# A change to a kernel

A Trainium2 kernel in raw Bass. Each change is traced through the code before it is run; then its result is given, and at the end why.

## The inputs

From the reference program:

~~~python
D_MODEL = 1024
BATCH = 1
SEQ = 256
DEPTH = 2
D_MIX = 2 * D_MODEL
SSD_WIDTH = D_MIX // 2
SSD_HEAD_DIM = 64
SSD_HEADS = SSD_WIDTH // SSD_HEAD_DIM
SSD_GROUPS = 2
SSD_STATE = 64
SSD_CONV = 4
SSD_CHUNK = 128
D_XBC = SSD_WIDTH + 2 * SSD_GROUPS * SSD_STATE
D_SSD_IN = SSD_WIDTH + D_XBC + SSD_HEADS
MLSTM_WIDTH = D_MIX // 4
MLSTM_HEAD_DIM = 128
MLSTM_HEADS = MLSTM_WIDTH // MLSTM_HEAD_DIM
MLSTM_CONV = 4
MLSTM_CHUNK = 128
D_MLSTM_IN = 2 * MLSTM_WIDTH + 2 * MLSTM_HEADS
RWKV_WIDTH = D_MIX // 4
RWKV_HEAD_DIM = 64
RWKV_HEADS = RWKV_WIDTH // RWKV_HEAD_DIM
RWKV_DECAY_RANK = 64
RWKV_AAA_RANK = 64
RWKV_GATE_RANK = 128
D_RWKV_IN = 3 * RWKV_WIDTH + RWKV_DECAY_RANK + RWKV_AAA_RANK + RWKV_GATE_RANK
D_IN = D_SSD_IN + D_MLSTM_IN + D_RWKV_IN
D_FF = 2816
FFN_HALF = 0.5
EPS = 1e-6
RWKV_GN_EPS = 64e-5
_first_inputs = first_inputs
_narrow_inputs = first_inputs
CTX_LEN = 256
GRID_W = 64
N_MIXERS = 2
FFN_DIM = 2816
N_FOURIER_GROUPS = 4
RET_HEADS = 4
N_MOD = 9
def setup_inputs(seed=0):
    out = dict(first_inputs(seed))
    for name, value in second_inputs(seed + 1).items():
        if name != "x":
            out[name + "_2"] = value
    return out
def setup_inputs(seed=0):
    import zlib
    import numpy as np
    out = dict(_drawn_inputs(seed))
    spreads = {}
    factors = {'ctx_2': 7.327,
     'c_ctx_2': 6.366,
     'ada_b_2': 8.0,
     'norm_g_2': 8.0,
     'final_g_2': 7.871,
     'four_b_2': 64.0,
     'ret_decay_2': 7.111}
    for name, (base, spread) in spreads.items():
        noise = np.random.default_rng([zlib.crc32(name.encode()), seed]).standard_normal(out[name].shape)
        drawn = base * np.exp(spread * noise) if base else spread * noise
        out[name] = jnp.asarray(drawn.astype(out[name].dtype))
    for name, factor in factors.items():
        out[name] = (out[name] * factor).astype(out[name].dtype)
    return out
~~~

## The kernel

This version passes the check below. Parts that the changes do not touch are left out, as marked.

~~~python
from contextlib import ExitStack
import numpy as np
import concourse.bass as bass
from concourse import mybir
F32 = mybir.dt.float32
F32R = mybir.dt.float32r
ALU = mybir.AluOpType
ACT = mybir.ActivationFunctionType
AX = mybir.AxisListType.X
P = 128
DECAY = float(np.exp(-0.5))
COLS1 = [("n1", 8), ("nm", 8), ("n2", 8), ("cw", 56), ("cb", 14), ("sn", 8), ("mn", 4), ("mu", 14),
         ("w0", 4), ("a0", 4), ("kk", 4), ("ka", 4), ("rk", 4), ("lw", 4), ("lb", 4)]
NCOL1 = sum(n for _, n in COLS1)
NCOLS = 2 * NCOL1 + 2 * 24 + 2 * 72 + 32
MASKS = ["ident", "tri", "ones", "negT", "neg", "bones", "l2", "l2t", "l4", "l8", "l16", "l32", "l64", "i2"]
RAW = 8
ROWS = 27648
END = 229248
LINE = 128
ALL = slice(None)
class Line:
    def __init__(self, sem):
        self.sem, self.n, self.at, self.counting = sem, 0, {}, True
class Part:
    def __init__(self, line, who):
        self.line, self.who = line, who
    def mark(self, *key):
        line = self.line
        line.n += 1
# ... lines 31 to 39 left out
    def __init__(self, sem, count=1):
# ... lines 41 to 50 left out
        self.eng, self.chained, self.seen, self.before = eng or Counting(), chained, {}, None
# ... lines 52 to 60 left out
        return self.eng
    def mark(self, part, *key):
        inc = part.mark(*key)
        self.before = part.line.sem, part.line.n
        return inc
def mm(p, o, l, r, start=True, stop=True):
    return p().matmul(o, l, r, start=start, stop=stop, skip_group_check=True)
def mm3(p, o, wh, wl, xh, xl, start, stop):
    mm(p, o, wh, xh, start, False)
    mm(p, o, wh, xl, False, False)
    return mm(p, o, wl, xh, False, stop)
def bc(a, n):
    return a.unsqueeze(1).broadcast_to([a.shape[0], n, a.shape[1]])
def bl(a, n):
    return a.unsqueeze(2).broadcast_to([a.shape[0], a.shape[1], n])
def v256(b):
    return b[:, :].rearrange("p (a b) -> p a b", b=256)
def v128(b):
    return b[:, :].rearrange("p (a b) -> p a b", b=128)
def v64(b):
    return b[:, :].rearrange("p (a b) -> p a b", b=64)
def half(c):
    return slice((c % 2) * 256, (c % 2) * 256 + 256)
class Map:
    def __init__(self, nc, at, over=""):
        self.nc, self.at, self.name = nc, at, over
    def take(self, name, *shape, dt=F32):
        t = self.nc.alloc_sbuf_tensor_at(self.name + name, [P, *shape], dt, offset=self.at)
        self.at += (4 * int(np.prod(shape)) + 31) // 32 * 32
        assert self.at <= END
        return t[tuple(ALL for _ in range(len(shape) + 1))]
    def over(self, name):
        return Map(self.nc, self.at, self.name + name)
    def split(self, name, *shape):
        return self.take(name + "_h", *shape, dt=F32R), self.take(name + "_l", *shape, dt=F32R)
class Core:
    def __init__(self, nc, A, ctx):
        self.nc, self.A, self.ctx = nc, A, ctx
        self.lines, self.stages, self.order, self.opening = {}, {}, [], {}
        m = Map(nc, (nc.sbuf_base + LINE - 1) // LINE * LINE)
        at = [m.at + 8192 * i for i in range(5)] + [END - 8192 * (2 + i) for i in range(RAW - 5)]
        m.at = at[4] + 8192
        self.raw = [Map(nc, at[i]).take(f"raw{i}", 2048) for i in range(RAW)]
        self.far = at[3]
        self.lo = [Map(nc, at[i]).take(f"lo{i}", 2048, dt=F32R) for i in range(RAW)]
# ... lines 106 to 118 left out
        m.at = (m.at + LINE) // 256 * 256 + LINE
        self.free, self.end = m.at, END
        self.hi.append(Map(nc, m.at).take("hi2", 2048, dt=F32R))
# ... lines 122 to 132 left out
        self.xa = [self.xt[:, t, :] for t in range(2)]
        self.ring = [Loads(self.sem(f"ring{i}")) for i in range(RAW)]
        self.wac, self.wdv = Part(self.line("w", "hi"), 0), Part(self.line("w", "lo"), 0)
    def sem(self, name):
        return self.ctx.enter_context(self.nc.semaphore("s_" + name))
    def line(self, kind, engine):
        key = f"{kind}_{engine}"
        if key not in self.lines:
            self.lines[key] = Line(self.sem(key))
        return self.lines[key]
    def at(self, offset, name, *shape):
        return Map(self.nc, self.free + offset).take(name, *shape)
    def split(self, offset, name, *shape):
        return Map(self.nc, self.free + offset).split(name, *shape)
    def area(self, his=2):
        return Map(self.nc, self.free + (8192 if his == 3 else 0))
    def col(self, l, name, i=0, n=1):
        at = l * NCOL1
        for nm, w in COLS1:
            if nm == name:
                break
            at += w
        return self.cols[:, at + i:at + i + n]
    def plan(self):
        phase, used, turn, count = {}, [], {}, [0] * RAW
        self.tiles, self.weights, self.phase = [], [], []
        places = 5
        for pos, name in enumerate(self.order):
# ... lines 161 to 180 left out
        for pos, name in enumerate(self.order):
            ends[name, self.phase[pos]] = pos
        first = 0
        for w, (s, n, r, width, pos) in enumerate(self.weights):
            if n == 0 and s.spare is not None:
                self.hi.append(s.spare)
                self.hislot.append((len(self.hi) - 1, None))
                self.early[next(i for i, n in enumerate(used) if n + 4 > w)].append(w)
# ... lines 189 to 200 left out
            if before is not None:
                t, _, _, _, free = self.weights[before]
                if self.phase[free] >= t.phases - t.tail:
                    free = ends[t.key, t.phases - 1]
                    if t is not s and free > first:
                        first = max(first, ends[s.key, 0])
                first = max(first, free)
                assert free < pos
                if free == first:
# ... lines 210 to 216 left out
        _, _, _, _, i, count, _ = self.tiles[r]
# ... lines 218 to 229 left out
        before = self.hislot[w][1]
# ... lines 231 to 240 left out
        for src, width, s, _, i, _, before in self.tiles:
# ... lines 242 to 252 left out
    def run(self, name, e, split=None):
        going = {}
        for pos, which in enumerate(self.order):
# ... lines 256 to 258 left out
            for w in self.early[pos] if split else ():
                split(e, w)
            next(going[which], None)
            for w in self.late[pos] if split else ():
                split(e, w)
class Stage:
    phases, his, places, since, tail, spare, his_first, near, hold = 1, 0, 0, (), 1, None, 0, 5, {}
    def __init__(self, K, kind, who, after=()):
        self.K, self.after, self.tiles, self.mine, self.last_of = K, after, {}, [], {}
# ... lines 268 to 283 left out
class Setup(Stage):
# ... lines 285 to 290 left out
        K, A = self.K, self.K.A
# ... lines 292 to 301 left out
        K, A = self.K, self.K.A
# ... lines 303 to 311 left out
    def vector(self, v):
        v().memset(self.K.st[:, 500:501], -0.5).then_inc(*v.mark(self.dv, "half"))
# ... lines 314 to 317 left out
    def gpsimd(self, g):
        g.wait_ge(*self.dv["half"])
# ... lines 320 to 334 left out
        K = self.K
# ... lines 336 to 350 left out
class Norm(Stage):
    idle = None
    def __init__(self, K, who, before, rows, hs, xs, o, scale, bias=None, mod=None, turn=None):
        super().__init__(K, "norm", who)
        self.before, self.rows, self.hs, self.scale, self.bias, self.mod = before, rows, hs, scale, bias, mod
        self.xs, self.o = xs, o
        n = len(rows)
        self.turn, self.phases = turn or list(range(n)), n + 1
        self.pairs = [[(c, 0), (c + 1, 0)] for c in range(0, 8, 2)] if n == 2 else [[(c, 0), (c, 1)] for c in range(8)]
# ... lines 360 to 363 left out
        at = 2 * (j % 4) if len(self.rows) == 2 else 2 + 2 * (j % 3)
# ... lines 365 to 371 left out
    def tensor(self, p):
        K = self.K
# ... lines 374 to 379 left out
        p.wait_ge(*self.dv["xs", self.turn[-1]])
        for j, pair in enumerate(self.pairs):
            for m, (c, s) in enumerate(pair):
# ... lines 383 to 385 left out
                for t in range(2):
                    p.wait_ge(*(self.dv if c < 4 else self.ac)["xs", 2 * s + t])
                    x = p().transpose(b[:, t * 128:(t + 1) * 128], self.xs[:, 2 * s + t, c * 128:(c + 1) * 128], K.ident)
                x.then_inc(*p.mark(self.pe, "tr", j, m))
        yield
    def scalar(self, a):
        halves = [slice(0, 512), slice(512, 1024)]
        for i, t in enumerate(self.turn):
            for h, c in enumerate(halves):
                for s in self.before:
                    s.row(a, t, h)
                a().activation(self.xs[:, t, c], self.rows[t][:, c], ACT.Square, scale=1.0 / 32,
# ... lines 398 to 404 left out
        for j, pair in enumerate(self.pairs):
# ... lines 406 to 416 left out
            a().activation(self.hs[0][self.part(j)], self.out(j), ACT.Copy).then_inc(*a.mark(self.ac, "hi", j))
        yield
    def scaled_act(self, a, t):
        a.wait_ge(*self.po["r", t])
        a().activation(self.xs[:, t, 512:1024], self.rows[t][:, 512:1024], ACT.Copy,
                       scale=self.r[:, t:t + 1]).then_inc(*a.mark(self.ac, "xs", t))
    def scaled_dve(self, v, t):
        v.wait_ge(*self.po["r", t])
        v().tensor_scalar(self.xs[:, t, 0:512], self.rows[t][:, 0:512], self.r[:, t:t + 1], None,
                          ALU.mult).then_inc(*v.mark(self.dv, "xs", t))
    def vector(self, v):
        for i, t in enumerate(self.turn):
# ... lines 429 to 437 left out
        for j, pair in enumerate(self.pairs):
# ... lines 439 to 451 left out
        K, at = self.K, 8 * (3 * j + 1)
# ... lines 453 to 455 left out
    def low(self, v, j):
        v.wait_ge(*self.ac["hi", j])
        v().tensor_tensor(self.hs[1][self.part(j)], self.out(j), self.hs[0][self.part(j)].bitcast(F32),
# ... lines 459 to 474 left out
        K = self.K
# ... lines 476 to 490 left out
        K = self.K
# ... lines 492 to 511 left out
class Gated:
    def __init__(self, gates, rows, rot):
        self.gates, self.rows, self.rot = gates, rows, rot
    def vector(self, v, s, k, t, h, bank):
        c = slice(h * 512, (h + 1) * 512)
        o = self.rot[:, h, :]
        self.gates.done(v)
        v().tensor_tensor(o, bank[:, :], self.gates.gb[:, t // 2, c], ALU.mult).then_inc(*v.mark(s.dv, "out", k, t, h))
# ... lines 520 to 523 left out
class Half:
    gates = None
# ... lines 526 to 536 left out
class Ffn(Stage):
    def __init__(self, K, who, norm, finish, gu, down, parts, nt, rot, hf):
        super().__init__(K, "ffn", who)
        self.norm, self.finish, self.parts, self.nt = norm, finish, parts, nt
        self.his, self.places = (3, 8) if nt == 2 else (2, 7)
        self.rot, self.hf, self.tail, self.loads = rot, hf, nt, ()
        ph, j, n = 0, 0, 0
        self.groups, self.hold = [], {}
        for k, count in enumerate(parts):
# ... lines 546 to 558 left out
            if k < len(parts) - 1:
                self.hold[n], ph = ph, ph + nt - 1
        self.phases = ph + nt - 1
    def pair(self, k, j):
        ps = self.K.ps
        if self.nt == 2:
            return ps[j % 3][:, 0:256], ps[j % 3][:, 256:512]
        at = 4 * (k % 2) + 2 * (j % 2)
        return ps[at][:, :], ps[at + 1][:, :]
    def back(self, k, t, h):
        if self.nt == 2:
# ... lines 570 to 573 left out
    def tensor(self, p):
        K, nt, N, hs, hf = self.K, self.nt, 128 * self.nt, self.norm.hs, self.hf
        self.enter(p)
        n, J = 0, 0
        for k, count in enumerate(self.parts):
            for j in range(count):
                wh, wl = (w.rearrange("p (k h n) -> p k h n", k=8, h=2) for w in self.ready(p, n))
                if nt == 2 and J >= 3:
                    p.wait_ge(*self.dv["mul", J - 3])
                if nt == 4 and j >= 2:
                    p.wait_ge(*self.dv["mul", J - 2])
                elif nt == 4 and k:
                    p.wait_ge(*self.dv["out", k - 1, j, 1])
                for h, o in enumerate(self.pair(k, J)):
                    for c in range(8):
                        if J == 0:
                            self.norm.ready(p, c)
                        x = mm3(p, o, wh[:, c, h, :], wl[:, c, h, :], hs[0][:, c, 0:N], hs[1][:, c, 0:N], c == 0, c == 7)
                x.then_inc(*p.mark(self.pe, "tile", n))
                n, J = n + 1, J + 1
                yield
            if nt == 4 and k:
                p.wait_ge(*self.dv["out", k - 1, 3, 1])
            if k == 0 and self.finish.gates:
                p.wait_ge(*self.finish.gates.rows.ac["row"])
            for group in self.groups[k]:
                parts = [(i, c) for i in group for c in range(min(2, count - 2 * i))]
                ends = group == self.groups[k][-1]
                if ends:
                    order = [(a, t) for t in range(nt) for a in parts]
                else:
                    order = [(a, t) for a in parts for t in range(nt)]
                for at, ((i, chunk), t) in enumerate(order):
                    wh, wl = (w.rearrange("p (c n) -> p c n", n=1024)[:, chunk, :] for w in self.ready(p, n + i - group[0]))
                    j = 2 * i + chunk
                    p.wait_ge(*self.dv["lo", J - count + j])
                    if j == 0 and nt == 4 and t >= 2:
                        p.wait_ge(*self.dv["mul", J + t - 4])
                    rows = slice(t * 128, (t + 1) * 128)
                    for h in range(2):
                        c = slice(h * 512, (h + 1) * 512)
                        x = mm3(p, self.back(k, t, h)[:, :], hf[0][:, j, rows], hf[1][:, j, rows], wh[:, c], wl[:, c],
# ... lines 616 to 620 left out
                    if ends and (i, chunk) == parts[-1] and t < nt - 1:
# ... lines 622 to 624 left out
    def backed(self, k, t, h):
        n = sum(self.parts[:k + 1]) + sum((c + 1) // 2 for c in self.parts[:k + 1]) - 1
        return self.pe["tile", n] if (t, h) == (self.nt - 1, 1) else self.pe["back", k, t, h]
    def scalar(self, a):
        N = 128 * self.nt
# ... lines 630 to 633 left out
        for k, count in enumerate(self.parts):
            for j in range(count):
                s = self.rot[:, J % 3, :]
# ... lines 637 to 642 left out
                if k:
                    a.wait_ge(*self.backed(k - 1, self.nt - 1, 1))
                a().activation(self.hf[0][:, j, 0:N], s, ACT.Copy).then_inc(*a.mark(self.ac, "hi", J))
# ... lines 646 to 648 left out
            for g in self.groups[k]:
                for _ in range(self.nt if g == self.groups[k][-1] else 1):
# ... lines 651 to 654 left out
    def vector(self, v):
        N = 128 * self.nt
        self.enter(v)
        J = 0
        for k, count in enumerate(self.parts):
            for j in range(count):
                s = self.rot[:, J % 3, :]
# ... lines 662 to 665 left out
                v().tensor_tensor(self.hf[1][:, j, 0:N], s, self.hf[0][:, j, 0:N].bitcast(F32),
# ... lines 667 to 669 left out
            for g in self.groups[k]:
                if g == self.groups[k][-1]:
                    for t in range(self.nt):
# ... lines 673 to 675 left out
                        if t < self.nt - 1:
                            yield
                yield
class RowNorm(Stage):
    phases = 2
    def __init__(self, K, who, before, gain, junk, src, result=None, ctx=None):
        super().__init__(K, "rows", who)
        self.before, self.gain, self.junk, self.src, self.result, self.ctx = before, gain, junk, src, result, ctx
# ... lines 684 to 692 left out
    def scalar(self, a):
        K = self.K
        for t in range(2):
            for h in range(2):
# ... lines 697 to 699 left out
                a().activation(self.junk[:, t, c], K.xa[t][:, c], ACT.Square, scale=1.0 / 32,
# ... lines 701 to 708 left out
    def vector(self, v):
        K = self.K
        v.wait_ge(*self.loaded.all)
        for t in range(2):
# ... lines 713 to 717 left out
            for h in range(2):
                c = slice(512 * h, 512 * h + 512)
                v().scalar_tensor_tensor(out=K.xa[t][:, c], in0=K.xa[t][:, c], scalar=r, in1=self.gain[:, c], op0=ALU.mult,
                                         op1=ALU.mult).then_inc(*v.mark(self.dv, "x", t, h))
            yield
    def store(self, sp):
        o = self.result.rearrange("o (t p) d -> t p (o d)", p=P)
        for t in range(2):
            for h in range(2):
                c = slice(512 * h, 512 * h + 512)
                sp.wait_ge(*self.dv["x", t, h])
                sp().dma_start(o[t][:, c], self.K.xa[t][:, c]).then_inc(*self.stored.mark())
        sp.wait_ge(*self.stored.all)
class Mixer:
    def __init__(self, K, l):
# ... lines 733 to 737 left out
        assert m.at == K.free + 10240
        self.hx = m.split(who + "hx", 8, 256)
        self.gl = m.take(who + "gl", 256)
        assert m.at == K.free + ROWS
        far = Map(K.nc, K.far)
# ... lines 743 to 746 left out
        self.ys = out.split("ys", 16, 256)
# ... lines 748 to 766 left out
        self.Xt = Map(K.nc, first).take(who + "Xt", 2, 1024)
        self.zt = Map(K.nc, first + 8192).take(who + "zt", 2, 1024)
        self.sw = Map(K.nc, first + 16384).take(who + "sw", 3, 4, 128)
        self.ot = Map(K.nc, first + 24576).take(who + "ot", 2, 512)
        rest = Map(K.nc, first + 28672).over(who + "rest")
# ... lines 772 to 780 left out
        xt, zt = (Map(K.nc, first + i).split(who + f"ys{i}", 4, 256) for i in (0, 8192))
# ... lines 782 to 784 left out
def project_t(s, p, hx, norm, q, n, bank):
    wh, wl = (w.rearrange("p (k n) -> p k n", k=8) for w in s.ready(p, n))
    for m in range(2):
        for k in range(8):
            norm.ready(p, k)
            c = slice(m * 128, (m + 1) * 128)
            x = mm3(p, bank[:, m * 256:(m + 1) * 256], wh[:, k, c], wl[:, k, c], hx[0][:, k, :], hx[1][:, k, :],
# ... lines 792 to 797 left out
        self.l, self.M, self.norm = l, M, norm
# ... lines 799 to 810 left out
        A, l, small = self.K.A, self.l, self.M.small
# ... lines 812 to 816 left out
        K = self.K
# ... lines 818 to 829 left out
        K, us = self.K, self.M.us
# ... lines 831 to 841 left out
class Prep(Stage):
# ... lines 843 to 852 left out
    def tensor(self, p):
        K, M, ps = self.K, self.M, self.K.ps
        t1, A, D = M.t[1], self.ac, self.dv
# ... lines 856 to 858 left out
        for j, name in enumerate(("w", "a")):
            rows = slice(64 * j, 64 * j + 64)
            for c in range(4):
                mm(p, ps[2 * j + c // 2][:, half(c)], M.small[rows, c * 128:(c + 1) * 128],
# ... lines 863 to 872 left out
        for c in range(4):
            mm(p, ps[c // 2][:, half(c)], M.spread[0:8, c, :], M.t[2][0:8, 0, :]).then_inc(*p.mark(self.pe, "rn", c))
# ... lines 875 to 877 left out
        for c in range(4):
            mm(p, ps[2 + c // 2][:, half(c)], K.bones, M.t[3][:, c, :]).then_inc(*p.mark(self.pe, "rk", c))
        yield
        p.wait_ge(*D["kkn", 1])
        for q, name in enumerate(("v", "KR0", "abe", "k")):
# ... lines 883 to 905 left out
    def scalar(self, a):
        K, M, l, ps = self.K, self.M, self.l, self.K.ps
# ... lines 908 to 914 left out
        for c in range(4):
            a.wait_ge(*self.pe["w", c | 1])
            a().activation(M.sgw[:, c, :], ps[c // 2][:, half(c)], ACT.Sigmoid,
                           bias=K.col(l, "w0", c)).then_inc(*a.mark(self.ac, "w", c))
        yield
        for c in range(4):
            a.wait_ge(*self.pe["a", c | 1])
            a().activation(M.ab[:, c, :], ps[2 + c // 2][:, half(c)], ACT.Sigmoid,
# ... lines 923 to 943 left out
        K, M, l, ps = self.K, self.M, self.l, self.K.ps
# ... lines 945 to 1002 left out
class Inv(Stage):
# ... lines 1004 to 1007 left out
    def tensor(self, p):
        K, M, ps = self.K, self.M, self.K.ps
        E, D, A, G = self.pe, self.dv, self.ac, self.po
        self.enter(p)
        for T in range(2):
# ... lines 1013 to 1073 left out
            for i in range(2):
# ... lines 1075 to 1079 left out
                for h in range(8):
                    c, j = divmod(h, 2)
                    hs, os = slice(h * 64, (h + 1) * 64), slice(64 * j, 64 * j + 64)
                    mm(p, b[os, c * 128:c * 128 + 64], M.nT[rs, T * 8 + h, 0:64], M.bet[rs, T, hs])
                    mm(p, b[os, c * 128 + 64:c * 128 + 128], M.cht[rs, T, hs], M.vt[rs, T, hs], True, False)
                    x = mm(p, b[os, c * 128 + 64:c * 128 + 128], M.bet[rs, T, hs], M.nT[rs, T * 8 + h, 64:128],
# ... lines 1086 to 1089 left out
        K, M, ps = self.K, self.M, self.K.ps
# ... lines 1091 to 1113 left out
    def vector(self, v):
        K, M, ps, D = self.K, self.M, self.K.ps, self.dv
        self.enter(v)
        strict = bc(K.mask2[:, 0, :], 2)
        for T in range(2):
# ... lines 1119 to 1125 left out
            for j in range(2):
                gs = slice(4 * j, 4 * j + 4)
                v.wait_ge(*self.pe["tm", T, j])
                v().tensor_tensor(M.Tm[:, gs, :], v128(ps[j]), bc(K.l2, 4), ALU.mult).then_inc(*v.mark(D, "Tm0", T, j))
                v().tensor_tensor(M.Tm[:, gs, :], bc(K.ident, 4), M.Tm[:, gs, :],
                                  ALU.subtract).then_inc(*v.mark(D, "Tm", T, j))
            v().tensor_tensor(M.TT[:, 0:4, :], M.AB[:, 0:4, 0, :], bc(K.l2t, 4), ALU.mult).then_inc(*v.mark(D, "TTm", T))
            v().tensor_tensor(M.TT[:, 0:4, :], bc(K.ident, 4), M.TT[:, 0:4, :],
# ... lines 1134 to 1163 left out
    def gpsimd(self, g):
        K, M, G = self.K, self.M, self.po
        self.enter(g)
        for T in range(2):
            for j in range(2):
# ... lines 1169 to 1172 left out
                g().tensor_tensor(M.CT[:, gs, :], M.AB[:, gs, 0, :], bc(K.lvl[0], 4),
                                  ALU.mult).then_inc(*g.mark(G, "CT", T, 0, j))
            g().tensor_tensor(M.TT[:, 4:8, :], M.AB[:, 4:8, 0, :], bc(K.l2t, 4), ALU.mult).then_inc(*g.mark(G, "TTm", T))
            g().tensor_tensor(M.TT[:, 4:8, :], bc(K.ident, 4), M.TT[:, 4:8, :],
                              ALU.subtract).then_inc(*g.mark(G, "TT0", T, 1))
            yield
            for L in range(5):
                for j in range(2):
                    if L < 4:
                        gs = slice(4 * j, 4 * j + 4)
                        g.wait_ge(*self.pe["x", T, L, j])
                        g().tensor_tensor(M.CT[:, gs, :], M.AB[:, gs, 0, :], bc(K.lvl[L + 1], 4),
# ... lines 1185 to 1189 left out
class Scan(Stage):
# ... lines 1191 to 1196 left out
        K, M, ps, E, D = self.K, self.M, self.K.ps, self.pe, self.dv
# ... lines 1198 to 1248 left out
    def scalar(self, a):
        M, l = self.M, self.l
        self.enter(a)
        for i, nm in enumerate(("mlstm_wq", "mlstm_wk", "mlstm_wv")):
# ... lines 1253 to 1281 left out
        K, M, l, ps, E, D = self.K, self.M, self.l, self.K.ps, self.pe, self.dv
# ... lines 1283 to 1326 left out
class Rest(Stage):
# ... lines 1328 to 1330 left out
        self.M, self.norm, self.prep = M, norm, prep
# ... lines 1332 to 1338 left out
    def tensor(self, p):
        K, M, E, hx = self.K, self.M, self.pe, self.M.hx
        for q in range(7):
            if q == 3:
                K.idle(p, 7, 7)
            wh, wl = (w.rearrange("p (k n) -> p k n", k=8) for w in self.ready(p, q))
            if q >= 4:
                p.wait_ge(*self.ev.dv["conv", 2 * q - 7])
            for m in range(2):
                c = slice(m * 128, (m + 1) * 128)
                for k in range(8):
                    self.norm.ready(p, k)
                    x = mm3(p, self.bank(q)[:, m * 256:(m + 1) * 256], wh[:, k, c], wl[:, k, c], hx[0][:, k, :],
# ... lines 1352 to 1356 left out
        wh, wl = (w.rearrange("p (k n) -> p k n", k=8) for w in self.ready(p, 7))
        p.wait_ge(*self.ev.dv["conv", 7])
        for T in range(2):
            c = slice(T * 128, (T + 1) * 128)
            for k in range(8):
                x = mm3(p, self.bank(7)[:, T * 32:T * 32 + 24], hx[0][:, k, c], hx[1][:, k, c], wh[:, k, :], wl[:, k, :],
# ... lines 1363 to 1367 left out
        for q in range(3):
# ... lines 1369 to 1371 left out
            for kh in range(2):
                n = 8 + 2 * q + kh
                wh, wl = (w.rearrange("p (k n) -> p k n", k=4) for w in self.ready(p, n))
                for T in range(2):
                    c = slice(T * 128, (T + 1) * 128)
                    for k in range(4):
                        kk = 4 * kh + k
                        x = mm3(p, self.bank(2 * q + T)[:, :], hx[0][:, kk, c], hx[1][:, kk, c], wh[:, k, :], wl[:, k, :],
# ... lines 1380 to 1383 left out
class RestOut(Stage):
    phases = 25
    def __init__(self, K, l, M, rest, inv):
        super().__init__(K, "rout", f"rout{l}")
# ... lines 1388 to 1390 left out
        K, M, E = self.K, self.M, self.rest.pe
# ... lines 1392 to 1428 left out
    def vector(self, v):
        K, M, D = self.K, self.M, self.dv
# ... lines 1431 to 1440 left out
        two = lambda a: a.rearrange("p (t h) -> p t h", t=2)
# ... lines 1442 to 1444 left out
        v().tensor_tensor(M.g8, M.dg[:, :, 16:24], bc(K.rows[:, R0 + 48:R0 + 56], 2), ALU.add).then_inc(*v.mark(D, "g8"))
# ... lines 1446 to 1452 left out
        v().tensor_scalar(M.nA, M.nA, -1.0, None, ALU.mult).then_inc(*v.mark(D, "A"))
        v().tensor_tensor(two(M.ad), two(M.dt), bc(M.nA, 2), ALU.mult).then_inc(*v.mark(D, "ad"))
# ... lines 1455 to 1477 left out
class Ssd(Turned):
# ... lines 1479 to 1488 left out
        K, M, ps, E, D, A = self.K, self.M, self.K.ps, self.pe, self.dv, self.ac
# ... lines 1490 to 1569 left out
    def scalar(self, a):
        K, M, ps, E, D, A = self.K, self.M, self.K.ps, self.pe, self.dv, self.ac
        self.enter(a)
        for n in range(4):
# ... lines 1574 to 1576 left out
            if n == 1:
                a.wait_ge(*D["en"])
                a().activation(self.wd, self.en, ACT.Exp).then_inc(*a.mark(A, "wd"))
                a().activation(self.xa1, self.acu[:, 16:32], ACT.Exp).then_inc(*a.mark(A, "xa"))
# ... lines 1581 to 1609 left out
    def vector(self, v):
        K, M, ps, E, D, A = self.K, self.M, self.K.ps, self.pe, self.dv, self.ac
# ... lines 1612 to 1627 left out
        for n in range(10):
            if n < 7:
                self.segments(v, n + 1)
            if n < 8:
# ... lines 1632 to 1634 left out
                v().tensor_tensor(x, x, bc(M.cb[:, g, T, :], 4), ALU.mult).then_inc(*v.mark(D, "M", n))
# ... lines 1636 to 1659 left out
        K, M, T, g, q = self.K, self.M, n // 4, n // 2 % 2, n % 2
# ... lines 1661 to 1669 left out
    def add_across(self, v, g):
        M = self.M
        tmp, x = M.xw[:, g * 512:(g + 1) * 512], M.Xt[:, 1, g * 512:(g + 1) * 512]
        v.wait_ge(*self.ac["xa"])
# ... lines 1674 to 1679 left out
        K, M = self.K, self.M
# ... lines 1681 to 1697 left out
class Mlstm(Turned):
# ... lines 1699 to 1713 left out
    def tensor(self, p):
        K, M, ps, E, D, A = self.K, self.M, self.K.ps, self.pe, self.dv, self.ac
        xcc, xm, qT, kT, vt, Dm = M.xc[:, 10:14, :], M.xm, self.qT, self.kT, self.vt, self.Dm
        four = [slice(h * 128, (h + 1) * 128) for h in range(4)]
# ... lines 1718 to 1744 left out
        for T in range(2):
            p.wait_ge(*A["qk", 1 + T])
            for h in range(4):
                x = mm(p, ps[4 if T else 7][:, four[h]], xm[:, h, tok[T]], M.sw[:, 2, h, :])
# ... lines 1749 to 1756 left out
        for h in range(4):
            x = mm(p, ps[6][:, four[h]], M.kt[:, h, :], M.vw[:, h, :])
# ... lines 1759 to 1766 left out
        for T in range(2):
            p.wait_ge(*D["s", T])
            for h in range(4):
                x = p().transpose(ps[4 if T else 5][:, four[h]], Dm[T][:, h, :], K.ident)
# ... lines 1771 to 1776 left out
        for h in range(4):
            mm(p, ps[6][:, four[h]], qT[:, h, tok[1]], self.Cs[:, h, :])
# ... lines 1779 to 1801 left out
        K, M, ps, E, D, A = self.K, self.M, self.K.ps, self.pe, self.dv, self.ac
# ... lines 1803 to 1866 left out
        K, M, ps, E, D, A = self.K, self.M, self.K.ps, self.pe, self.dv, self.ac
# ... lines 1868 to 1948 left out
class MixOut(Stage):
# ... lines 1950 to 1954 left out
        self.which = [6, 7, 0, 1, 2, 3, 4, 5]
# ... lines 1956 to 1965 left out
    def tensor(self, p):
        K = self.K
        yield
        p.wait_ge(*self.ssd.dv["lo", 7])
        for q in range(7):
            parts = [(q + i, c) for i in range(2 if q == 6 else 1) for c in range(2)]
            order = [(a, t) for t in range(2) for a in parts] if q == 6 else [(a, t) for a in parts for t in range(2)]
            for at, ((n, c), t) in enumerate(order):
                wh, wl = (w.rearrange("p (c n) -> p c n", n=1024)[:, c, :] for w in self.ready(p, n))
                yh, yl = self.chunk(p, 2 * self.which[n] + c)
                first, last, rows = (n, c) == (0, 0), (n, c) == (7, 1), slice(t * 128, (t + 1) * 128)
                for h in range(2):
                    s = slice(h * 512, (h + 1) * 512)
                    x = mm3(p, K.ps[2 * t + h][:, :], yh[:, rows], yl[:, rows], wh[:, s], wl[:, s], first, last)
# ... lines 1980 to 2011 left out
class Out(Stage):
# ... lines 2013 to 2021 left out
    def tensor(self, p):
        K, ys = self.K, self.ys
        self.enter(p)
        yield
        for q in range(7):
            parts = [(q + i, c) for i in range(2 if q == 6 else 1) for c in range(2)]
            order = [(a, t) for t in range(2) for a in parts] if q == 6 else [(a, t) for a in parts for t in range(2)]
            for at, ((n, chunk), t) in enumerate(order):
                wh, wl = (w.rearrange("p (c n) -> p c n", n=1024)[:, chunk, :] for w in self.ready(p, n))
# ... lines 2031 to 2035 left out
                for h in range(2):
                    c = slice(h * 512, (h + 1) * 512)
                    x = mm3(p, K.ps[4 + 2 * t + h][:, :], ys[0][:, j, rows], ys[1][:, j, rows], wh[:, c], wl[:, c],
# ... lines 2039 to 2076 left out
class Fourier(Stage):
    his, phases, places, tail = 2, 15, 7, 4
    def __init__(self, K, who, before, l, rows, finish):
        super().__init__(K, "four", who)
        self.before, self.l, self.rows, self.finish = before, l, rows, finish
        self.Z, self.fs = K.at(0, "fZ", 2, 4, 257), K.split(16384, "fs", 8, 512)
        self.wx, self.d2, self.mid = K.at(67584, "fwx", 1024), K.at(63488, "fd2", 2, 512), K.at(71680, "fmid", 256)
        self.wxs = [Map(K.nc, K.free + at).take(f"fwx{at}", 1024, dt=F32R) for at in (12288, 67584)]
        self.hT, self.rot, self.d1 = K.at(72704, "fhT", 8, 256), K.at(80896, "frot", 2, 512), K.at(84992, "fd1", 2, 257)
        self.sines, self.fx = K.at(87104, "fsin", 2, 256), K.split(98304, "fx", 512)
        self.xs = [K.at(0, "fxs0", 2, 1024), K.at(90112, "fxs", 2, 1024)]
        self.ms, self.r = K.st[:, 0:4].rearrange("p (t h) -> p t h", h=2), K.st[:, 8:10]
        self.first, self.second = Loads(K.sem("four_first")), Loads(K.sem("four_second"), 2)
        for q, t in enumerate(back_tiles(K.A["four_w_2"], 0, 8)):
# ... lines 2091 to 2100 left out
    def tensor(self, p):
        K, E = self.K, self.pe
        yield
        for s in range(2):
            for i in range(21):
# ... lines 2106 to 2111 left out
                if i < 8:
                    for t in range(2):
                        p.wait_ge(*(self.dv if i < 4 else self.ac)["xs", s, t])
                        x = p().transpose(b[:, t * 128:(t + 1) * 128], self.xs[s][:, t, i * 128:(i + 1) * 128], K.ident)
# ... lines 2116 to 2121 left out
                else:
                    g = i - 16
                    p.wait_ge(*self.second.all)
                    for h in range(2 if g < 4 else 1):
                        for m in range(2):
                            if g < 4:
                                self.emptied(p, 21 * s + 8 + 4 * m + g)
                                z, o = self.Z[:, m, g, h * 128:(h + 1) * 128], b[:, half(h)]
                            else:
                                z, o = self.Z[:, m, :, 256], b[0:4, 0:256]
                            x = mm(p, o, z, self.d2[:, m, half(h)], m == 0, m == 1)
# ... lines 2133 to 2137 left out
        for q in range(4):
            wh, wl = (w.rearrange("p (c n) -> p c n", n=1024) for w in self.ready(p, q))
            order = [(jj, t) for jj in range(2) for t in range(4)] if q < 3 else [(jj, t) for t in range(4) for jj in range(2)]
            for at, (jj, t) in enumerate(order):
# ... lines 2142 to 2146 left out
                for h in range(2):
                    b, ns = K.ps[2 * t + h], slice(h * 512, (h + 1) * 512)
                    x = mm3(p, b[:, :], self.fs[0][:, j, c], self.fs[1][:, j, c], wh[:, jj, ns], wl[:, jj, ns], j == 0, False)
                    if j == 7:
                        p.wait_ge(*self.dv["lo", 1, 4])
                        x = mm3(p, b[:, :], *(f[0:5, c] for f in self.fx), *(w[0:5, ns] for w in self.wxs), False, True)
# ... lines 2153 to 2159 left out
    def scalar(self, a):
        K, E, A, l = self.K, self.pe, self.ac, self.l
# ... lines 2162 to 2165 left out
        for s in range(2):
            for i in range(21):
# ... lines 2168 to 2180 left out
                elif i >= 16:
# ... lines 2182 to 2188 left out
                    if g:
                        a.wait_ge(*self.dv["e", n - 1])
                        a().activation(self.fs[0][:, 2 * g - 2:2 * g, half(s)], self.rot[:, (g - 1) % 2, :].rearrange(
                            "p (a b) -> p a b", a=2), ACT.Copy).then_inc(*a.mark(A, "hi", s, g - 1))
                    if g == 4:
                        a.wait_ge(*self.dv["e", n])
                        a().activation(self.fx[0][0:5, half(s)], self.mid[0:5, :], ACT.Copy).then_inc(*a.mark(A, "hi", s, 4))
# ... lines 2196 to 2207 left out
    def squares(self, a, s):
        for t in range(2):
            for h in range(2):
                c = slice(512 * h, 512 * h + 512)
                self.before.row(a, 2 * s + t, h)
                a().activation(self.xs[s][:, t, c], self.rows[2 * s + t][:, c], ACT.Square, scale=1.0 / 32,
                               accum_out=self.ms[:, t, h:h + 1]).then_inc(*a.mark(self.ac, "sq", s, t, h))
    def norm_act(self, a, s):
        for t in range(2):
            a.wait_ge(*self.po["r", s, t])
            a().activation(self.xs[s][:, t, 512:1024], self.rows[2 * s + t][:, 512:1024], ACT.Copy,
                           scale=self.r[:, t:t + 1]).then_inc(*a.mark(self.ac, "xs", s, t))
    def vector(self, v):
        K, E, D, l = self.K, self.pe, self.dv, self.l
# ... lines 2222 to 2226 left out
        for s in range(2):
            for i in range(21):
                n = 21 * s + i
                if self.mine_dve(n):
# ... lines 2231 to 2237 left out
                    elif i < 20:
                        g = i - 16
                        u, sines, o = self.bank(n)[:, 0:256], self.sines[:, g % 2, :], self.rot[:, g % 2, :]
# ... lines 2241 to 2245 left out
                    else:
# ... lines 2247 to 2251 left out
                        fx = (slice(0, 5), half(s))
# ... lines 2253 to 2271 left out
    def low(self, v, s, g):
        fs = (ALL, slice(2 * g, 2 * g + 2), half(s))
        v.wait_ge(*self.ac["hi", s, g])
        v().tensor_tensor(self.fs[1][fs], self.rot[:, g % 2, :].rearrange("p (a b) -> p a b", a=2),
                          self.fs[0][fs].bitcast(F32), ALU.subtract).then_inc(*v.mark(self.dv, "lo", s, g))
    def norm_dve(self, v, s):
# ... lines 2278 to 2281 left out
        for t in range(2):
            v.wait_ge(*self.po["r", s, t])
            v().tensor_scalar(self.xs[s][:, t, 0:512], self.rows[2 * s + t][:, 0:512], self.r[:, t:t + 1], None,
                              ALU.mult).then_inc(*v.mark(self.dv, "xs", s, t))
# ... lines 2286 to 2297 left out
class Ret(Stage):
# ... lines 2299 to 2301 left out
        self.norm, self.yT = norm, yT
        self.cs = K.area().take("rcs", 2, 256)
        self.far, self.which = m.take("rfar", 2, 4, 256), m.take("rwhich", 2, 2, 256)
# ... lines 2305 to 2316 left out
    def project(self, p, h, kh):
        K, hs = self.K, self.norm.hs
        wh, wl = (w.rearrange("p (k n) -> p k n", k=4) for w in self.ready(p, 6 * h + kh))
        for m in range(2):
            for k in range(4):
# ... lines 2322 to 2324 left out
                mm3(p, K.ps[0][:, m * 256:(m + 1) * 256], wh[:, k, n0:n0 + 128], wl[:, k, n0:n0 + 128],
                    hs[0][:, kk, 0:256], hs[1][:, kk, 0:256], kk == 0 and m == 0, kk == 7)
        for m in range(2):
            if h == 0:
                self.norm.ready(p, 7 if m or kh else 3)
            for k in range(4):
                n0, kk = 256 + m * 128, 4 * kh + k
                x = mm3(p, K.ps[1 + m][:, :], wh[:, k, n0:n0 + 128], wl[:, k, n0:n0 + 128], hs[0][:, kk, :],
                        hs[1][:, kk, :], kk == 0, kk == 7)
        x.then_inc(*p.mark(self.pe, "tile", 6 * h + kh))
    def halves(self, p, h, kh, first, banks):
        K, hs, D, A, n = self.K, self.norm.hs, self.dv, self.ac, 6 * h + first + kh
        wh, wl = (w.rearrange("p (k n) -> p k n", k=4) for w in self.ready(p, n))
        for t, b in enumerate(banks):
# ... lines 2339 to 2345 left out
            for k in range(4):
                kk = 4 * kh + k
                x = mm3(p, K.ps[b][:, :], hs[0][:, kk, c], hs[1][:, kk, c], wh[:, k, :], wl[:, k, :], kk == 0, kk == 7)
        x.then_inc(*p.mark(self.pe, "tile", n))
    def tensor(self, p):
        K, ps, E, D, A = self.K, self.K.ps, self.pe, self.dv, self.ac
# ... lines 2352 to 2354 left out
        for h in range(4):
# ... lines 2356 to 2360 left out
            for tj in range(4):
                keys, c = self.qr[:, 1] if tj < 2 else self.qk[:, 2], slice(tj % 2 * 128, tj % 2 * 128 + 128)
                for m in range(2):
                    x = mm(p, ps[tj // 2][:, half(tj)], keys[:, m, c], self.qr[:, 0, m, :], m == 0, m == 1)
# ... lines 2365 to 2394 left out
        K, ps, E, D, A, C = self.K, self.K.ps, self.pe, self.dv, self.ac, self.K.A
# ... lines 2396 to 2435 left out
    def vector(self, v):
        K, ps, E, D, A = self.K, self.K.ps, self.pe, self.dv, self.ac
# ... lines 2438 to 2444 left out
        for h in range(4):
            c2, s2 = bc(self.cs[:, 0, :], 2), bc(self.cs[:, 1, :], 2)
# ... lines 2447 to 2493 left out
def network(K):
    A, order, stages = K.A, K.order, K.stages
    filled, rows_of = [0], []
    def put(name, stage):
        stages[name], stage.key = stage, name
        return stage
# ... lines 2500 to 2509 left out
    def ffn(s, gates=(), late=0):
        gates = list(gates)
        for k, count in enumerate(s.parts):
            for j in range(count):
                run(s)
                if s.nt == 4:
# ... lines 2516 to 2518 left out
                if gates and j >= late:
                    run(gates.pop(0))
            for g in s.groups[k]:
                if len(g) == 1:
                    for _ in range(s.nt if g == s.groups[k][-1] else 1):
                        run(s)
                    if s.nt == 2:
                        fill(2)
    def join(s, *norms):
        norm = norms[-1]
# ... lines 2529 to 2531 left out
                if t:
                    run(norm)
                run(norms[0])
            elif s.tail < 4 or t:
                run(norm)
        if s.tail == 4 or len(norms) > 1:
            run(norm)
# ... lines 2539 to 2545 stand in the diff
                          K.at(8192 + 16384, name + "rot", 3, 256), K.split(ROWS + 16384, name + "hf", 22, 256)))
        s.since = since
        norm.idle = None if before is setup else (0, 15) if which == 1 else (4, 15)
        if before is setup:
            for _ in range(3):
                run(norm)
            run(setup)
        else:
            join(before, norm)
        if (l, which) != (1, 2):
            ffn(s)
        return s
    def mixers(l, before):
        M = Mixer(K, l)
        norm = put(f"mn{l}", Norm(K, f"mn{l}", [before], K.xa, M.hx, K.at(ROWS, f"mn{l}xs", 2, 1024),
                                  K.at(ROWS + 8192, f"mn{l}no", 3, 512), lambda c, s: K.col(l, "nm", c)))
        norm.idle = 0, 14
        prw = put(f"prw{l}", ProjRw(K, l, M, norm))
        prep = put(f"prep{l}", Prep(K, l, M, prw))
        inv = put(f"inv{l}", Inv(K, l, M, prep))
        scan = put(f"scan{l}", Scan(K, l, M, inv))
        rest = put(f"rest{l}", Rest(K, l, M, norm, prep))
        ev = put(f"rout{l}", RestOut(K, l, M, rest, inv))
        ssd = put(f"ssd{l}", Ssd(K, l, M, scan, ev))
        ml = put(f"ml{l}", Mlstm(K, l, M, scan, ev, ssd))
        out = put(f"out{l}", MixOut(K, f"out{l}", M, rest, scan, ssd, ml, A["w_out"][l], Whole(K.xa)))
# ... lines 2572 to 2619 left out
        for i in range(10):
            run(rest)
        beside(scan, 10)
        conv(2)
        for s in "osmsmsmsmsmsmsmsmsmsmsmsmsmsmsmsmomomomomoo":
            run({"s": ssd, "m": ml, "o": out}[s])
        return out, [ssd, ml]
# ... lines 2627 to 2633 stand in the diff
                                    lambda c, v: K.mods[:, l, 24 * j + c, v:v + 1], (l, j), turn))
        if j == 0:
            rows_of.append(put(f"grow{l}", GateRows(K, l, norm, 6)))
        gates = put(name + "g", Gates(K, name + "g", [norm], rows_of[l], j, nt // 2, gb))
        s = put(name, Ffn(K, name, norm, Gated(gates, rows, K.at(fin, name + "fin", 2, 512)), A["ffn_gu_2"][l, j // 2],
                          A["ffn_w_down_2"][l, j // 2], parts, nt, K.at(rot, name + "rot", 3, N), hf))
        if spare:
            s.spare = Map(K.nc, K.free + spare).take(name + "hi", 2048, dt=F32R)
        return norm, [rows_of[l]] * (0 if j else 2) + [gates], s
    setup = put("set", Setup(K))
    K.setup, K.ada = setup, put("ada", Ada(K, setup))
    run(setup)
    K.opening = {0: 3, 1: 4}
    ct = Map(K.nc, K.end - 8192).take("ct", 2, 1024)
    both = K.xa + [ct[:, t, :] for t in range(2)]
    s = setup
    for l in range(2):
        s = first(l, 1, s)
        s = first(l, 2, *mixers(l, s))
    rows1 = put("rows1", RowNorm(K, "rows1", [s], K.at(89088, "fn", 1024), K.at(ROWS, "junk1", 2, 1024), A["final_norm"],
                                 None, ct))
    s.loads = [rows1]
    norm, gates, half = half_ffn(0, 0, 4, [11, 11], both, rows1, ROWS, ROWS + 16384, (0, 72704), 16384, 93184, 89088,
                                 (ROWS, 50176), 16384, [2, 3, 0, 1])
    norm.idle = 0, 30
    ffn(s, [norm, norm], late=8)
    fill_to(36)
    join(s, rows1, norm)
    ffn(half, gates)
    gb, rot = K.at(49152, "four_gb", 2, 1024), K.at(59392, "four_fin", 2, 512)
    gates = put("fourgates", Gates(K, "fourg", [half], rows_of[0], 1, 2, gb))
    four = put("four", Fourier(K, "four", half, 0, both, Gated(gates, both, rot)))
    for s in (half, half, four, half, half, four, gates, four, four, four, four, four, four):
        run(s)
    for _ in range(3):
        run(four)
    norm, gates, half = half_ffn(0, 2, 4, [11, 11], both, four, 0, 16384, (45056, 61440), 90112, 77824, 83968, (0, 22528),
                                 90112)
    norm.idle = 0, 17
    join(four, norm)
    ffn(half, gates)
    fill_to(72)
    before = half
    norm, gates, half = half_ffn(1, 0, 4, [11, 11], both, before, 45056, 61440, (0, 16384), 90112, 32768, 38912,
                                 (45056, 67584), 69632)
    norm.idle = 0, 22
    join(before, norm)
    ffn(half, gates)
    yT, hs = K.at(8192, "retyT", 16, 256), K.split(24576, "reths", 8, 512)
    m = Map(K.nc, K.free + 57344)
    norm = put("retn", Norm(K, "retn", [half], both, hs, K.at(8192, "retxs", 4, 1024), K.at(57344, "retno", 3, 512),
                            lambda c, v: K.sct[:, c, v:v + 1], lambda c, v: K.mods[:, 1, 24 + c, v:v + 1], (1, 1)))
    ret = put("ret", Ret(K, "ret", norm, yT, ct, m))
    ret.spare = K.area().take("rethi", 2048, dt=F32R)
    assert m.at <= K.end - 2 * 8192, (m.at, K.end - 2 * 8192)
    ys = K.split(24576, "ys", 16, 256)
    gb, rot = K.at(57344, "retgb", 1, 1024), K.at(63488, "retfin", 2, 512)
    gates = put("retgates", Gates(K, "retg", [ret], rows_of[1], 1, 1, gb))
    rout = put("retout", Out(K, "retout", [ret], A["ret_w_out_2"][0], yT, ys, Gated(gates, K.xa, rot), 6))
    norm.idle = 0, 22
    join(half, norm)
    for _ in range(ret.phases):
        run(ret)
    for q in range(rout.phases - rout.tail):
# ... lines 2698 to 2704 stand in the diff
    join(rout, norm)
    ffn(half, gates)
    K.final = put("rows2", RowNorm(K, "rows2", [half], K.at(83968, "fg", 1024), K.at(53248, "junk2", 2, 1024), A["final_g_2"],
                                   K.out))
    half.loads = [K.final]
    for _ in range(half.tail):
        run(half)
# ... lines 2712 to 2714 left out
        K = Core(nc, A, ctx)
        K.out = out
# ... lines 2717 to 2775 left out
def layout(x):
# ... lines 2777 to 2809 left out
    for n in ("x", "mlstm_wq", "mlstm_wk", "mlstm_wv", "rwkv_w_up", "rwkv_a_up", "rwkv_g_up", "w_out", "ctx_2",
              "final_norm", "final_g_2", "ret_w_out_2"):
# ... lines 2812 to 2821 left out
        one = {"n1": x["ffn1_norm"][l], "nm": x["mix_norm"][l], "n2": x["ffn2_norm"][l], "cb": cb,
               "sn": x["ssd_norm"][l], "mn": x["mlstm_norm"][l], "mu": x["rwkv_shift_mu"][l], "w0": x["rwkv_w0"][l],
               "a0": x["rwkv_a0"][l], "kk": x["rwkv_k_k"][l], "ka": x["rwkv_k_a"][l],
               "rk": x["rwkv_r_k"][l], "lw": x["rwkv_ln_w"][l], "lb": x["rwkv_ln_b"][l]}
# ... lines 2826 to 2840 left out
    arrays, A = {}, {}
# ... lines 2842 to 2844 left out
        A[name] = nc.dram_tensor("in_" + name, a.shape, mybir.dt.from_np(a.dtype), kind="ExternalInput").ap()
# ... lines 2846 to 2849 left out
~~~

## The check

Each version is built for the chip and then run in the instruction-level simulator with its race detector on. The run must end, and the outputs must be finite and agree with the reference within bounds. A version can fail by a data race, a semaphore race, a deadlock, NaN or inf, wrong values, a read of memory that it has not written, or a refusal by the build. The simulator fills memory that was never written with NaN and refuses most reads of bytes that still belong to an earlier tile.

## Change 1, to the kernel above

~~~diff
--- before.py
+++ after.py
@@ -68,6 +68,9 @@
 def mm3(p, o, wh, wl, xh, xl, start, stop):
     mm(p, o, wh, xh, start, False)
     mm(p, o, wh, xl, False, False)
+    return mm(p, o, wl, xh, False, stop)
+def mm2(p, o, wh, wl, both, xh, stop):
+    mm(p, bc(o, 2), wh, both, False, False)
     return mm(p, o, wl, xh, False, stop)
 def bc(a, n):
     return a.unsqueeze(1).broadcast_to([a.shape[0], n, a.shape[1]])
@@ -144,6 +147,9 @@
         return Map(self.nc, self.free + offset).take(name, *shape)
     def split(self, offset, name, *shape):
         return Map(self.nc, self.free + offset).split(name, *shape)
+    def joined(self, at, name):
+        both = Map(self.nc, self.free + at).take(name, 2, 8, 256, dt=F32R)
+        return both[:, 0], both[:, 1], both
     def area(self, his=2):
         return Map(self.nc, self.free + (8192 if his == 3 else 0))
     def col(self, l, name, i=0, n=1):
@@ -588,7 +594,10 @@
                     for c in range(8):
                         if J == 0:
                             self.norm.ready(p, c)
-                        x = mm3(p, o, wh[:, c, h, :], wl[:, c, h, :], hs[0][:, c, 0:N], hs[1][:, c, 0:N], c == 0, c == 7)
+                        if nt == 2 and c:
+                            x = mm2(p, o, wh[:, c, h, :], wl[:, c, h, :], hs[2][:, :, c, :], hs[0][:, c, :], c == 7)
+                        else:
+                            x = mm3(p, o, wh[:, c, h, :], wl[:, c, h, :], hs[0][:, c, 0:N], hs[1][:, c, 0:N], c == 0, c == 7)
                 x.then_inc(*p.mark(self.pe, "tile", n))
                 n, J = n + 1, J + 1
                 yield
@@ -2539,7 +2548,7 @@
         run(norm)
     def first(l, which, before, since=()):
         name, gain = f"f{which}{l}", "n1" if which == 1 else "n2"
-        norm = put(name + "n", Norm(K, name + "n", [before], K.xa, K.split(8192, name + "hs", 8, 256),
+        norm = put(name + "n", Norm(K, name + "n", [before], K.xa, K.joined(8192, name + "hs"),
                                     K.at(ROWS, name + "xs", 2, 1024), K.at(ROWS + 8192, name + "no", 3, 512),
                                     lambda c, s: K.col(l, gain, c)))
         s = put(name, Ffn(K, name, norm, Half(K.xa), A[f"ffn{which}_w_gate_up"][l], A[f"ffn{which}_w_down"][l], [22], 2,
@@ -2627,7 +2636,10 @@
     def half_ffn(l, j, nt, parts, rows, before, xs, o, hs, gb, rot, fin, hf, spare, turn=None):
         name, N = f"half{l}{j}", 128 * nt
         gb = K.at(gb, name + "gb", nt // 2, 1024)
-        hs = [Map(K.nc, K.free + at).take(f"{name}hs{i}", 8, N, dt=F32R) for i, at in enumerate(hs)]
+        if nt == 2:
+            hs = K.joined(hs, name + "hs")
+        else:
+            hs = [Map(K.nc, K.free + at).take(f"{name}hs{i}", 8, N, dt=F32R) for i, at in enumerate(hs)]
         hf = [Map(K.nc, K.free + at).take(f"{name}hf{i}", max(parts), N, dt=F32R) for i, at in enumerate(hf)]
         norm = put(name + "n", Norm(K, name + "n", [before], rows[:nt], hs, K.at(xs, name + "xs", nt, 1024),
                                     K.at(o, name + "no", 3, 512), lambda c, v: K.sct[:, c, v:v + 1],
@@ -2698,7 +2710,7 @@
         run(rout)
         if q < 1:
             run(gates)
-    norm, gates, half = half_ffn(1, 2, 2, [22], K.xa, rout, 8192, 16384, (53248, 61440), 69632, 79872, 75776, (8192, 30720),
+    norm, gates, half = half_ffn(1, 2, 2, [22], K.xa, rout, 8192, 16384, 53248, 69632, 79872, 75776, (8192, 30720),
                                  None)
     half.since = [ret]
     norm.idle = 0, 21
~~~

### Trace

1. The hunks, in order.
 - `mm2` is new: two matmuls, the first into `bc(o, 2)` with `both` as moving operand, the second `wl` by `xh` into `o`.
 - `joined` is new: one F32R tensor of shape 2 by 8 by 256, returned as first half, second half and whole.
 - `Ffn.tensor` calls `mm2` where `nt == 2 and c`, and `mm3` otherwise. The banks are `ps[j % 3]`, and marks and waits are unchanged.
 - `first` swaps `K.split(8192, ...)` for `K.joined(8192, ...)`.
 - `half_ffn` builds `hs` through `joined` when `nt == 2`.
 - The last call passes `53248` in place of `(53248, 61440)`.

2. Addresses first. `take` reserves 4 bytes times the product of the shape, rounded up to 32. The old split of 8 by 256 gave 8192 bytes twice, at `free + 8192` and `free + 16384`. `joined` takes 2·8·256·4 = 16384 bytes from `free + 8192`, ending at `free + 24576`. Element `[p, 1, c, n]` sits 8192 bytes after `[p, 0, c, n]`, so the low half lands on the old low tensor. In `first`, `rot` still starts at `8192 + 16384` = 24576, exactly at the end. For half12, 53248 + 16384 = 69632, which is where `gb` begins, and 53248 + 8192 = 61440 matches the old second offset. No byte moves.

3. Could a caller hand `joined` a tuple, or an `nt == 4` caller hand `take` an integer? Three `half_ffn` calls visible with `nt` 4 pass `(0, 72704)`, `(45056, 61440)` and `(0, 16384)`, and reach the `else` list. The only call with 2 passes 53248. Each argument fits its branch.

4. Who writes `hs`, and under which name? `Norm` writes `self.hs[0][self.part(j)]` on the ScalarE and `self.hs[1][self.part(j)]` on the VectorE. These index entries 0 and 1, so a third entry disturbs neither. `both[:, 0]` leaves a `[P, 8, 256]` view, the shape `split` gave. Partial indexing followed by further slicing already occurs in `self.qr[:, 1]` and `keys[:, m, c]`. The dtype remains F32R, so `.bitcast(F32)` on the high half keeps its 4-byte width. The lines of `part` are left out, but the view it indexes has the old shape.

5. Is `hs[2]` present wherever the new branch runs? It runs for `nt == 2`. The printed `Ffn` constructions are in `first` (joined) and in `half_ffn` (joined when 2). The four FFNs of the two layers and half12 are covered, and nothing with `nt` 4 indexes entry 2.

6. The loop by hand, J = 0, h = 0, bank `ps[0][:, 0:256]`.
 - c = 0: `mm3` with start True, then two adds. The first matmul clears the bits of the whole 2 KiB bank in all four quadrants, overwrites columns 0..255 and sets their bits.
 - c = 1: `mm2` sends `hs[2][:, :, 1, :]`, shape `[128, 2, 256]`, into `bc(o, 2)`, also `[128, 2, 256]`, then adds `wl` by `hs[0][:, 1, :]`.
 - c = 4 does likewise with chunk 4.
 - c = 7: the second matmul carries stop = True and is the returned `x`.
 Then h = 1 begins with start True on columns 256..511. That clears the bits of columns 0..255 as well, but group h = 0 issued its last matmul already and its data stay. The group order within the bank is sequential.

7. Is the first `mm2` matmul legal in size? The moving operand has 2·256 = 512 columns, at the 128 by 512 limit. The output names 512 positions over 256 distinct fp32 columns, all within one half bank, so it crosses no bank. The contraction dimension is 128 partitions on both operands: `wh[:, c, h, :]` is `[128, 128]`. Partition steps come from dim 0; the new dim has step 2048 elements on the moving side and 0 on the output. Neither step leaves its row, and 2048 fits the 16-bit step field.

8. Do two visits to one PSUM column within one matmul both add? For columns 0..255 the stream first brings `wh` by high values, then 256 columns later `wh` by low values into the same words. The Trainium skill's PSUM page says a matmul without `first_mm` adds where the bit is set and overwrites where it is clear, element by element. The bits are set by c = 0, and `mm2` passes start False, so the first visit adds, and the second adds onto it if elements are taken in turn. The page does not speak of an output with step 0, nor of read-after-write inside one matmul; the only stated ban on naming an element twice concerns DMA destinations. The sum wanted is wh·xh + wh·xl + wl·xh, which the element rule yields. Had only the last visit survived, wh·xh would vanish for chunks 1 to 7 and the result would be plainly wrong. This point stays the open risk.

9. Why is c = 0 kept on `mm3`? With start True, the page's "overwriting" could drop the first visit. The condition `nt == 2 and c` keeps that case out, so every `mm2` meets set bits. For h = 1, c = 0 is again `mm3` and sets bits of 256..511 before c = 1.

10. Does the wide read outrun the producers? At J = 0 `self.norm.ready(p, c)` precedes each chunk inside the c loop. The old `mm3` read `hs[1][:, c, 0:N]` in its second matmul after that same wait, so the wait must already cover both halves of chunk c. `hs[2][:, :, c, :]` names bytes `c·1024 .. +1023` of each half and nothing between, though the span crosses later chunks. The bytes read by `mm2` equal those read by the old pair.

11. Do later writers of `hs` see the reads done? Every read of chunk c comes before the returned `x`, and `x.then_inc(... "tile", n)` sits on the last matmul. The TensorE completes matmuls in program order, as the skill's TensorE page says, so that mark covers the joined reads. The reuse of a bank waits on `self.dv["mul", J - 3]`: J = 3 waits for J = 0 and reuses `ps[0]`; nothing moved around it. The VectorE and ScalarE have no new instruction.

12. Semaphore counts: per tile one increment before and after, none inside `mm2`. Names: `name + "hs"` replaces `hs_h`/`hs_l` or `hs0`/`hs1`, and no printed tensor of those stages carries that exact name.

13. Weighing. Addresses, names, waits and marks are unchanged in effect. The riskiest access is the step-0 PSUM output in `mm(p, bc(o, 2), wh, both, False, False)`; the line that supports it is the c = 0 `mm3`, which sets the bits, with start False thereafter, under the element-wise add rule. No printed line shows a failure. If it fails, lost partial sums would be the likeliest form, or a refusal of the repeated output. The forecast is a pass, with moderate confidence.

Verdict before the run: it passes the check (chance of passing: 62 in 100).

### Result

The version was refused by the build.

~~~text
AssertionError: Matmult output 0 (ps0): the access pattern [[512, 128], [0, 2], [1, 256]] ([step, count] pairs, steps in elements) names some elements more than once. No semaphore wait can go between two writes of one instruction, and bass does not define which of them stays (an accumulating DMA loses additions). Name each element once, or split the instruction into several, each waiting for the one before to complete.
  line 267, in run: next(going[which], None)
  line 598, in tensor: x = mm2(p, o, wh[:, c, h, :], wl[:, c, h, :], hs[2][:, :, c, :], hs[0][:, c, :], c == 7)
  line 73, in mm2: mm(p, bc(o, 2), wh, both, False, False)
  line 67, in mm: return p().matmul(o, l, r, start=start, stop=stop, skip_group_check=True)
~~~

## Why change 1 failed

Another version passed the same check. Against the failing version (the hunks that bear on the fault; 7 others are left out):

~~~diff
--- before.py
+++ after.py
@@ -68,9 +69,6 @@
 def mm3(p, o, wh, wl, xh, xl, start, stop):
     mm(p, o, wh, xh, start, False)
     mm(p, o, wh, xl, False, False)
-    return mm(p, o, wl, xh, False, stop)
-def mm2(p, o, wh, wl, both, xh, stop):
-    mm(p, bc(o, 2), wh, both, False, False)
     return mm(p, o, wl, xh, False, stop)
 def bc(a, n):
     return a.unsqueeze(1).broadcast_to([a.shape[0], n, a.shape[1]])
@@ -594,10 +589,7 @@
                     for c in range(8):
                         if J == 0:
                             self.norm.ready(p, c)
-                        if nt == 2 and c:
-                            x = mm2(p, o, wh[:, c, h, :], wl[:, c, h, :], hs[2][:, :, c, :], hs[0][:, c, :], c == 7)
-                        else:
-                            x = mm3(p, o, wh[:, c, h, :], wl[:, c, h, :], hs[0][:, c, 0:N], hs[1][:, c, 0:N], c == 0, c == 7)
+                        x = mm3(p, o, wh[:, c, h, :], wl[:, c, h, :], hs[0][:, c, 0:N], hs[1][:, c, 0:N], c == 0, c == 7)
                 x.then_inc(*p.mark(self.pe, "tile", n))
                 n, J = n + 1, J + 1
                 yield
~~~

The fault is the output operand of the first matmul in `mm2`: `mm(p, bc(o, 2), wh, both, False, False)`. `bc` is `a.unsqueeze(1).broadcast_to(...)`, so `o`, 256 fp32 columns of `ps0`, gets a middle dimension of count 2 and step 0.

The message prints that pattern: `[[512, 128], [0, 2], [1, 256]]`. Each partition is offered 2 × 256 = 512 results for 256 elements, so every element is named twice. The rule comes from the message: an output must name each element once, because no wait can stand between two writes of one instruction and the builder does not define which write stays. The PSUM page's rule, that a matmul without `first_mm` adds where the bit is set, does not cover two writes by one matmul.

The guard `if nt == 2 and c:` sends the first tile's c = 0 through `mm3`. The refusal therefore falls on c = 1, the first `mm2` call, while `run` traces the `tensor` generator.

The repair deletes `mm2` and restores the plain `mm3` call in `Ffn.tensor`. There `wh` by `xh` and `wh` by `xl` are two matmuls, each naming `o` once. The intended sum is the same, and the repeated output is gone rather than hidden from the check.

On a chip. The build refuses this version, so no program exists and nothing reaches a chip.

The trace in hindsight. Step 8 is where the forecast went wrong. It reached the right operand and noted that the PSUM page "does not speak of an output with step 0, nor of read-after-write inside one matmul". It then rested on the element-wise add rule "if elements are taken in turn". That rule was assumed to extend to repeats inside one instruction.

Step 7 asked only whether the operand was "legal in size": 512 columns, one bank, partition step, step field. It recorded step 0 on the output but never asked whether an output may repeat an element. `bc(o, 2)` with the definition of `bc` gives the pattern at once. Wherever the passing kernel prints `bc` inside an instruction, the broadcast is an input, as in `bc(K.ident, 4)`, so none was a precedent for an output.

Step 13 did list "a refusal of the repeated output" as a possible failure, yet ranked a pass above it. Its sentence "No printed line shows a failure" was false, since the diff prints `mm(p, bc(o, 2), wh, both, False, False)`, and the c = 0 `mm3` that it cites in support sets the bits but does not make a repeated output legal. The other counts hold: 16384 bytes for `joined`, step 2048 on the moving side, and the 69632 boundary.

To carry over. When a change puts a broadcast or any step-0 dimension on a matmul's output, check whether the pattern names an element more than once; the builder refuses that, and accumulation by separate matmuls does not license it.
